# Two transformer layers with windowed attention, pooling mix and gated FFN

A Trainium2 kernel in Tile, and a series of changes to it. Each change is traced through the code, then its result is given.

The kernel runs two layers over 1024 rows in two halves of 512; each layer mixes windowed attention with moving-average pooling and then runs a gated feed-forward part. Most large products are made of three F32R matmuls on high and low parts (`split`, `mm3`) that accumulate in PSUM banks of the tags `acc`, `msc` and `pv`. Side work such as attention groups, pooling and conditioning sums is written as Python generators, which `weave` issues between the matmuls of a main stream whenever their `due` falls behind the count of issued columns. Tile places the semaphores and gives each tag its slots; the pools `mix`, `up` and `down` use the same SBUF bytes one after the other through `region`. A read is ordered after a write only if the code issues the write first, so the interleaving done by `weave` and `finish_off` is part of correctness.

## The inputs

The reference program's inputs, by name, type and shape:

~~~text
x: float32 [1, 1024, 1024]
c: float32 [1, 1024]
positions: int32 [1, 1024]
ada_w: float32 [2, 1024, 6144]
ada_b: float32 [2, 6144]
w_in: float32 [2, 1024, 1280]
b_in: float32 [2, 1280]
sinks: float32 [2, 8]
pool_w: float32 [2, 4, 128, 128]
pool_scale: float32 [2, 512]
w_out: float32 [2, 1024, 1024]
w_gate: float32 [2, 1024, 2816]
w_up: float32 [2, 1024, 2816]
w_down: float32 [2, 2816, 1024]
g_pre_mix: float32 [2, 1024]
g_post_mix: float32 [2, 1024]
g_pre_ffn: float32 [2, 1024]
g_post_ffn: float32 [2, 1024]
~~~

## The kernel

This version passes the check below. Parts that the changes do not touch are left out, as marked.

~~~python
import math
from contextlib import ExitStack
import numpy as np
import concourse.bass as bass
import concourse.tile as tile
from concourse import mybir
from concourse.masks import make_identity
from concourse._compat import with_exitstack
F32 = mybir.dt.float32
F32R = mybir.dt.float32r
BF16 = mybir.dt.bfloat16
I32 = mybir.dt.int32
AF = mybir.ActivationFunctionType
ALU = mybir.AluOpType
PSUM = bass.MemoryType.PSUM
DRAM = bass.MemoryType.DRAM
P = 128
S = 1024
D = 1024
DEPTH = 2
NH = 8
NKV = 2
GRP = NH // NKV
HD = 64
ATT = NH * HD
KVW = NKV * HD
QK = ATT + KVW
QKV = ATT + 2 * KVW
POOLW = D - ATT
INW = QKV + POOLW
DFF = 2816
NFF = DFF // P
NPAIR = NFF // 2
KD = D // P
T = 512
NT = T // P
NHALF = S // T
WINDOWS = (2, 4, 8, 16)
HALO = 16
STEP = 12 * T
SW = 192
UW = 576
EPS = 1e-6
THETA = 500000.0
ROT = HD // 4
RH = ROT // 2
NEG = -1e30
SCALE = HD ** -0.5
RSQRT_MAGIC = 1597463007.0
ROUND_MAGIC = 12582912.0
def two_pi_parts():
    parts, rest = [], 2.0 * math.pi
    for _ in range(6):
        step = 2.0 ** (math.floor(math.log2(rest)) - 5)
        part = math.floor(rest / step) * step
        parts.append(part)
        rest -= part
    parts.append(float(np.float32(rest)))
    return parts
# ... lines 60 to 82 left out
):
    nc = tc.nc
    const = ctx.enter_context(tc.tile_pool(name="const", bufs=1))
    small = ctx.enter_context(tc.tile_pool(name="small", bufs=1))
    sb = ctx.enter_context(tc.tile_pool(name="sb", bufs=1))
    ps = ctx.enter_context(tc.tile_pool(name="ps", bufs=1, space=PSUM))
    dr = ctx.enter_context(tc.tile_pool(name="dr", bufs=1, space=DRAM))
    const.tile([P, 32], F32, name="fill")
    ident_r = const.tile([P, P], F32R, name="ident")
    const.tile([P, 56], F32, name="fill2")
    SMALL = dict(junk=1, st=9, rs=8, ss=4, halo=8, rows=1, cols=2, colp=4, sk=2)
    SHARED = dict(hT=8, fn=4, raw=2, hi=3, lo=3, sa=2, sb=2, ar=2, ada=1, ph=3, G=1)
    REGIONS = dict(
        mix=dict(cfa=2, cfb=2, qkv=5, bqkv=1, uT=4, pt=2, vz=5, qT=1, pth=4, pwh=1, pwl=1),
        up=dict(t2=8, t1=8, t3=8, b22=8, t4=8),
        down=dict(one_b21=1, two_b21=5, one_b12=1, two_b12=5, one_b22=1, two_b22=5, bh=5, bl=2),
    )
    now = {}
    def region(name):
        if "pool" in now:
            now.pop("pool").release()
        if name:
            now.update(name=name, pool=tc.alloc_tile_pool(name=name, bufs=1, reuse_waits="tile"))
    def t_(tag, shape, dt=F32):
        if tag in SMALL:
            return small.tile(shape, dt, tag=tag, name=tag, bufs=SMALL[tag])
        if tag in SHARED:
            return sb.tile(shape, dt, tag=tag, name=tag, bufs=SHARED[tag])
        return now["pool"].tile(shape, dt, tag=tag, name=tag, bufs=REGIONS[now["name"]][tag])
    WIDE = dict(raw=2048, hi=1024, lo=1024)
    def part(tag, n=512):
        tile_, used = now.get(tag, (None, WIDE[tag]))
        if used + n > WIDE[tag]:
            tile_, used = t_(tag, [P, WIDE[tag]], F32 if tag == "raw" else F32R), 0
        now[tag] = (tile_, used + n)
        return tile_[:, used : used + n]
    region("mix")
    def acc_bank():
        return ps.tile([P, 512], F32, tag="acc", name="acc", bufs=4)
    def msc_bank():
        return ps.tile([P, 512], F32, tag="msc", name="msc", bufs=3)
    eye = t_("G", [P, D])[:, :P]
    make_identity(nc, eye)
    NB = S // P
    pos_i = const.tile([P, NB], I32, name="pos_i")
    nc.gpsimd.dma_start(pos_i, positions[0].rearrange("(t p) -> p t", p=P))
    ones_r = const.tile([P, 1], F32R, name="ones_r")
    picks = const.tile([P, 7], F32R, name="picks")
    c_raw = const.tile([P, KD], F32, name="c_raw")
    c_act = const.tile([P, KD], F32, name="c_act")
    ident_made = nc.vector.tensor_copy(ident_r, eye)
    ident = ident_r.bitcast(F32)
    ones = t_("pt", [P, P])
    nc.vector.memset(ones, 1.0)
    nc.vector.tensor_copy(ones_r, ones[:, 0:1])
    ones = ones_r.bitcast(F32)
    pick_row = t_("pth", [P, 7])
    nc.vector.memset(pick_row, 0.0)
    nc.vector.memset(pick_row[:, 3:4], 1.0)
    nc.vector.tensor_copy(picks, pick_row)
    own = const.tile([P, P], F32, name="own")
    nc.gpsimd.memset(own, 1.0)
    nc.gpsimd.affine_select(
        out=own, in_=own, pattern=[[-1, P]], compare_op=ALU.is_ge,
        fill=0.0, base=0, channel_multiplier=1,
    )
    tpos = const.tile([P, HALO], I32, name="tpos")
    nc.gpsimd.iota(tpos, pattern=[[1, HALO]], base=1, channel_multiplier=0)
    rcnt = const.tile([P, len(WINDOWS), HALO], F32, name="rcnt")
# ... lines 152 to 157 left out
    cos_t = const.tile([P, NB, ROT], F32, name="cos_t")
    sin_t = const.tile([P, NB, ROT], F32, name="sin_t")
    ang = t_("pt", [P, NB, RH])
    turns = t_("pt", [P, NB, RH])
    pos_f = const.tile([P, NB], F32, name="pos_f")
# ... lines 163 to 182 left out
    def rotary_tables(prev):
        for table in (sin_t, cos_t):
            after(nc.scalar.activation(table, table, AF.Sin), prev)
    recent = {}
    def split(hi, lo, src):
        a = nc.scalar.activation(hi, src, AF.Copy)
        v = nc.vector.tensor_sub(lo, src, hi.bitcast(F32))
        for ins, prev in zip((a, v), recent.get("hold", ())):
            after(ins, prev)
        recent["cast"], recent["split"] = a, v
    def weight(*srcs):
        raw = part("raw")
        for psl, view, src in srcs:
            dst = raw[psl]
            if view:
                dst = dst.rearrange("p (a b) -> p a b", a=view)
            nc.sync.dma_start(dst, src)
        hi, lo = part("hi"), part("lo")
        split(hi, lo, raw)
        return hi, lo
    def after(ins, prev):
        tc.add_manual_dep(
            ins.ins, prev.ins.name,
            mybir.DependencyInfo(mybir.DependencyClass.NoSync, mybir.DependencyReason.DATA),
            reason="order on the same engine",
        )
    def one_ahead(makers):
        makers = iter(makers)
        held = [next(makers)()]
        def ask():
            now_ = held.pop()
            for make in makers:
                held.append(make())
                break
            return now_
        return ask
    ALLP = slice(0, P)
    tiles = [slice(t * P, (t + 1) * P) for t in range(NT)]
    issued = [0.0]
    DONE = float("inf")
    def mm(dst, lhs, rhs, start, stop):
        issued[0] += math.prod(dst.shape[1:])
        return nc.tensor.matmul(dst, lhs, rhs, start=start, stop=stop)
    def turn(dst, src, eye_):
        issued[0] += 2 * math.prod(dst.shape[1:])
        return nc.tensor.transpose(dst, src, eye_)
    def mm3(dst, lh, ll, rh, rl, first, last, prev=None):
        ins = mm(dst, lh, rh, first, False)
        if prev is not None:
            after(ins, prev)
        mm(dst, lh, rl, False, False)
        return mm(dst, ll, rh, False, last)
    class Chain:
        def __init__(self, steps, begin=0.0):
            self.steps, self.due = steps, issued[0] + begin * STEP
        def step(self):
            gap = next(self.steps, None)
            self.due = DONE if gap is None else issued[0] + gap * STEP
    class Chains:
        def __init__(self, steps, begin, period):
            self.rest, self.live = list(steps), []
            self.begin, self.period = issued[0] + begin * STEP, period
        @property
        def due(self):
            return min([c.due for c in self.live] + [self.begin if self.rest else DONE])
        def step(self):
            if self.rest and self.due == self.begin:
                self.live.append(Chain(self.rest.pop(0)))
                self.begin = max(self.begin, issued[0]) + self.period * STEP
            else:
                min(self.live, key=lambda c: c.due).step()
                self.live = [c for c in self.live if c.due < DONE]
    def weave(main, *sides):
        for _ in main:
            while sides:
                first = min(sides, key=lambda c: c.due)
                if first.due > issued[0]:
                    break
                first.step()
    def finish_off(*sides):
        while (first := min(sides, key=lambda c: c.due)).due < DONE:
            first.step()
# ... lines 265 to 278 left out
    def ada_sum(l, n0, got, whole=False):
        src = ada_w[l].rearrange("(p j) n -> p j n", j=KD)
        acc, ws = None, []
        for j in range(0, KD + 2, 2):
# ... lines 283 to 292 left out
            if j < KD:
                for i in (j, j + 1):
                    w = t_("ar", [P, 512])
                    nc.sync.dma_start(w, src[:, i, n0 : n0 + 512])
                    ws.append(w)
                yield
        if whole:
            got.append(acc)
        else:
            got += [t_("ph", [P, 512], F32R), t_("ph", [P, 512], F32R)]
            split(*got, acc)
        yield
    NROW = 6 * KD + 2 * KD + 4 + 4
    def load_col_rows(l):
        rows = t_("rows", [P, P])[:NROW]
        r = 0
        for src, n in (
            (ada_b[l], 6 * KD), (g_pre_mix[l], KD), (g_pre_ffn[l], KD),
            (pool_scale[l], 4), (b_in[l, QKV:INW], 4),
        ):
            nc.sync.dma_start(rows[r : r + n, :], src.rearrange("(r p) -> r p", p=P))
            r += n
        return rows
    def cols_of(rows):
        bank = msc_bank()
        nc.tensor.transpose(bank[:, :NROW], rows, ident[:NROW, :NROW])
        cols = t_("cols", [P, NROW])
        nc.vector.tensor_copy(cols, bank[:, :NROW])
        return cols
    FIRST_BLOCKS = (
# ... lines 323 to 351 left out
    def ada_first_row(ws):
        bank = msc_bank()[0:1, : ws[0].shape[1]]
        for j in range(KD):
            nc.tensor.matmul(bank, c_act[:, j : j + 1], ws[j], start=j == 0, stop=j == KD - 1)
        row = t_("ar", [P, 512])[0:1, : ws[0].shape[1]]
        recent["row"] = nc.scalar.activation(row, bank, AF.Copy)
        return row
    def ada_first_ab(b, acc, cols, ab):
        k0, nk = FIRST_BLOCKS[b][:2]
        bank = msc_bank()
# ... lines 362 to 370 left out
        ada_scale(ab, 0, o, cols)
    def ada_scale(ab, sub, o, cols):
        g0 = 6 * KD + sub * KD
        nc.vector.scalar_tensor_tensor(
            ab[:, 0, o], ab[:, 0, o], 1.0, cols[:, g0 + o.start : g0 + o.stop], op0=ALU.add, op1=ALU.mult
        )
    def ada_pair(l, sub, cols, ab):
        held = {}
        def close(r, hi, lo):
# ... lines 380 to 403 left out
        ]
    def ada_columns(l, sub, cols, ab):
        def close(r, acc):
            bank = msc_bank()
# ... lines 408 to 423 left out
    def ada_gate(l, sub):
        gates[l, sub] = row = dr.tile([1, D], F32, tag="gate", name="gate", bufs=2 * DEPTH)
# ... lines 426 to 442 left out
    def load_gate(l, sub):
        G = t_("G", [P, D])
        nc.sync.dma_start(G, gates[l, sub].to_broadcast([P, D]))
        return G
    ADA = KD // 2 + 1
    def ada_flow(jobs, ring, gap):
        ws = [(l, n0, j) for l, n0, _ in jobs for j in range(KD)]
        def load(i):
            if i < len(ws):
                l, n0, j = ws[i]
                src = ada_w[l].rearrange("(p j) n -> p j n", j=KD)
                nc.sync.dma_start(ring[i % len(ring)], src[:, j, n0 : n0 + 512])
# ... lines 455 to 477 left out
    CLOSE = 2.0
    def closing(close, got):
        yield from close(*got) or ()
    def ada_stream(jobs):
        for l, n0, close, *whole in jobs:
            got = []
            yield from ada_sum(l, n0, got, *whole)
            yield from close(*got) or ()
# ... lines 486 to 488 left out
    def square_sum(ss, t, i, src):
        junk = t_("junk", [P, 512], BF16)
        recent["square"] = nc.scalar.activation(
            junk, src, AF.Square, accum_out=ss[:, 2 * t + i : 2 * t + i + 1]
        )
    def inv_rms(ss):
        n = ss.shape[1] // 2
        sm = t_("rs", [P, 8])
        nc.vector.tensor_reduce(
            sm[:, :n], ss.rearrange("p (t i) -> p t i", i=2), axis=mybir.AxisListType.X, op=ALU.add
        )
        return rsqrt_mean(sm[:, :n], n)
    def square_sum_v(ss, t, i, src, junk):
        ins = nc.vector.tensor_tensor_reduce(
            out=junk, in0=src, in1=src, scale=1.0, scalar=0.0, op0=ALU.mult, op1=ALU.add,
            accum_out=ss[:, 2 * t + i : 2 * t + i + 1],
        )
        after(ins, ident_made)
    def stats(xs, ss, ts=range(NT), junk=None):
        for t in ts:
            for i in range(2):
# ... lines 510 to 514 left out
        return inv_rms(ss) if ts[-1] == NT - 1 else None
    def normalise(xs, rstd, into=None, cs=slice(0, D), hold=None):
        xs = [xt[:, cs] for xt in xs]
        into = [xt[:, cs] for xt in into] if into else xs
# ... lines 519 to 526 left out
    def pre_norm_raw(k, ab, prev, xs, hf=None, bank=None):
        if bank is None:
            bank = transposed(k, prev, xs)
        hf = part("raw") if hf is None else hf
        scale, shift = ab[:, 0, k : k + 1], ab[:, 1, k : k + 1]
        nc.scalar.activation(hf, bank, AF.Identity, bias=shift, scale=scale)
        return hf
# ... lines 534 to 541 left out
    def pre_norm_piece(k, ab, prev, xs, keep=None, hf=None, bank=None):
        hf = pre_norm_raw(k, ab, prev, xs, hf, bank)
        if keep is not None:
            nc.sync.dma_start(keep, hf)
        both = t_("hT", [P, 2 * T], F32R)
        hi, lo = both[:, 0:T], both[:, T : 2 * T]
        split(hi, lo, hf)
        return hi, lo
    def wide_tiles(tag):
        xs = []
        for _ in range(NT // 2):
            big = t_(tag, [P, 4, T]).rearrange("p (t i) n -> p t (i n)", t=2)
            xs += [big[:, i, :] for i in range(2)]
        return xs
    def load_residual(h, tag="cfa"):
        xs = wide_tiles(tag)
        for t in range(NT):
            nc.sync.dma_start(xs[t], spill[h][t * P : (t + 1) * P, :])
        return xs
    def post_norm(h, fn, ss, xs):
        rstd = inv_rms(ss)
        yield
        new = dr.tile([T, D], F32, tag=f"x{h}", name=f"x{h}", bufs=2)
# ... lines 565 to 577 left out
    def scaled_add(fn, rstd, G, xt):
        nc.vector.scalar_tensor_tensor(fn, fn, rstd, G, op0=ALU.mult, op1=ALU.mult)
        nc.vector.tensor_add(fn, fn, xt)
    def post_ffn(h, fn, ss, G, into=None):
        rstd = inv_rms(ss)
        new = dr.tile([T, D], F32, tag=f"x{h}", name=f"x{h}", bufs=2)
# ... lines 584 to 596 left out
        yield
    def inv_rms_ahead(s0, ahead):
        a, r, y, z = (t_("rs", [P, 8])[:, :1] for _ in range(4))
        nc.vector.scalar_tensor_tensor(a, s0, 1.0 / D, ahead, op0=ALU.mult, op1=ALU.add)
# ... lines 601 to 605 left out
        return y
    def finish(h, t, fn, ss, G, xt=None, ahead=None):
        rstd = inv_rms(ss[:, 2 * t : 2 * t + 2]) if xt is None else inv_rms_ahead(ss[:, 2 * t : 2 * t + 1], ahead)
        rows = slice(t * P, (t + 1) * P)
        for i in range(2):
            cs = slice(i * 512, (i + 1) * 512)
            if xt is None:
                x_ = t_("ar", [P, 512])
                nc.sync.dma_start(x_, spill[h][rows, cs])
                scaled_add(fn[t][:, cs], rstd, G[:, cs], x_)
            else:
                nc.vector.scalar_tensor_tensor(
                    fn[t][:, cs], fn[t][:, cs], rstd, xt[:, cs], op0=ALU.mult, op1=ALU.add
                )
            nc.sync.dma_start(out[0, h * T + rows.start : h * T + rows.stop, cs], fn[t][:, cs])
    def natural_proj(fn, left, wsrc, ss, G, last):
        K = len(left)
        lows = {}
        for nh in range(2):
            cs = slice(nh * 512, (nh + 1) * 512)
            banks = [acc_bank() for _ in range(NT)]
            for k in range(K):
                if nh == 0 and k == K - GRP:
                    finish_off(last)
                wh, wl = weight(*wsrc(k, nh))
                lh = part("hi")
                if k in lows:
                    ll = lows[k]
                    nc.scalar.activation(lh, left[k], AF.Copy)
                else:
                    if nh == 0 and k < 6:
                        lows[k] = t_("uT" if k < 4 else "pt", [P, UW], F32R)[:, :T]
                    ll = lows[k] if k in lows else part("lo")
                    split(lh, ll, left[k])
                for t in range(NT):
                    mm3(banks[t], lh[:, tiles[t]], ll[:, tiles[t]], wh, wl, k == 0, k == K - 1)
                    if k == K - 1:
                        square_sum(ss, t, nh, banks[t])
                        nc.vector.tensor_mul(fn[t][:, cs], banks[t], G[:, cs])
                    yield
    def run(stream, steps=0, *others):
        others = [[o, n, 0] for o, n in others]
        i = 0
        for _ in stream:
            i += 1
            for o in others:
                while o[2] * steps < o[1] * i:
                    o[2] += 1
                    next(o[0], None)
    def drain(stream):
        for _ in stream:
            pass
    halos = {}
    attn = {}
    def kv_rows(l, k):
        return weight(
            (ALLP, 2, w_in[l, k * P : (k + 2) * P, ATT:QKV].rearrange("(a p) n -> p a n", p=P))
        )
    def q_rows(l, k):
        return weight((ALLP, None, w_in[l, k * P : (k + 1) * P, 0:ATT]))
    def u_rows(l, k):
        return weight((ALLP, None, w_in[l, k * P : (k + 1) * P, QKV:INW]))
    def all_rows(rows, l, step=1):
        return [lambda k=k: rows(l, k) for k in range(0, KD, step)]
    def kv_pass(l, hT, par, qkvs, ask, pairs=None, fine=False):
        banks = pairs or [acc_bank() for _ in range(2)]
        dsts = [banks[t // 2][:, t % 2 * 256 : t % 2 * 256 + 256] for t in range(NT)]
# ... lines 673 to 688 left out
        for t in range(NT):
            nc.vector.tensor_add(qkvs[t][:, ATT:QKV], dsts[t], par["bq"][:, ATT:QKV])
    def q_pass(l, hT, par, qkvs, ask, first=None, fine=False):
        banks = [acc_bank() for _ in range(NT)]
        ends = []
# ... lines 694 to 713 left out
        for t in range(NT):
# ... lines 715 to 718 left out
            yield
    def u_pass(l, h, hT, cols, uts, piece_read, ask):
        banks = [acc_bank() for _ in range(4)]
        ends = []
        for k in range(KD):
            wh, wl = ask()
            if k >= KD - 2:
                ends.append((k, wh, wl))
                continue
            for g in range(4):
                sl = slice(g * P, (g + 1) * P)
                ins = mm3(banks[g], wh[:, sl], wl[:, sl], *hT[k], k == 0, False)
                yield
            piece_read(k, ins)
            yield
        for g in range(4):
            sl = slice(g * P, (g + 1) * P)
            for k, wh, wl in ends:
                ins = mm3(banks[g], wh[:, sl], wl[:, sl], *hT[k], False, k == KD - 1)
            ut = t_("uT", [P, UW])[:, : HALO + T]
            c0 = 6 * KD + 2 * KD + 4 + g
            nc.scalar.activation(ut[:, HALO:], banks[g], AF.Identity, bias=cols[:, c0 : c0 + 1])
            if h == 0:
                nc.gpsimd.memset(ut[:, 0:HALO], 0.0)
                halo = t_("halo", [P, HALO])
                nc.gpsimd.tensor_copy(halo, ut[:, T : T + HALO])
                halos[g] = halo
            else:
                nc.gpsimd.tensor_copy(ut[:, 0:HALO], halos[g])
            uts.append(ut)
            yield
        later.extend(lambda k=k: piece_read(k, ins) for k, _, _ in ends)
    def att_rotary(blk, qkv, room):
        rot = qkv[:, 0:QK].rearrange("p (n d) -> p n d", d=HD)
        both = rot[:, :, 0:ROT].rearrange("p n (o d) -> p n o d", o=2)
        nr = NH + NKV
        cb, sbc = (
            tab[:, blk : blk + 1, :].rearrange("p b (o d) -> p b o d", o=2).to_broadcast([P, nr, 2, RH])
            for tab in (cos_t, sin_t)
        )
        tmp = room[:, : 2 * nr * RH].rearrange("p (n o d) -> p n o d", n=nr, o=2)
        nc.vector.tensor_mul(tmp, both[:, :, ::-1, :], sbc)
        nc.vector.tensor_mul(both, both, cb)
        nc.vector.tensor_add(both, both, tmp)
    def att_vals(blk, qkv):
        vh = t_("vz", [P, 3, HD], F32R)
        vl = t_("vz", [P, 3, HD], F32R)
        for v in (vh, vl):
            nc.gpsimd.tensor_copy(v[:, 1, :], picks[:, 0:1].bitcast(F32).to_broadcast([P, HD]))
        vsrc = qkv[:, QK:QKV].rearrange("p (n d) -> p n d", d=HD)
        nc.scalar.activation(vh[:, 0:3:2, :], vsrc, AF.Copy)
        nc.vector.tensor_sub(vl[:, 0:3:2, :], vsrc, vh[:, 0:3:2, :].bitcast(F32))
        attn["v", blk] = (vh, vl)
    def att_keys(blk, qkv):
        stk = part("hi").rearrange("p (n o d) -> p n o d", n=NKV, o=4)
        hi, lo = stk[:, :, 0:4:3, :], stk[:, :, 1:3, :]
        ksrc = qkv[:, ATT:QK].rearrange("p (n o d) -> p n o d", n=NKV, o=1).to_broadcast([P, NKV, 2, HD])
        nc.scalar.activation(hi, ksrc, AF.Copy)
        nc.vector.tensor_sub(lo, ksrc, hi.bitcast(F32))
        return stk
    def att_keys_turned(blk, stk):
        bank = msc_bank()
        for n in range(NKV):
            for o in range(2):
                i = 2 * n + o
# ... lines 784 to 791 left out
        if blk + 1 < NB:
            nxt = t_("sa", [P, NKV * 2, 2 * P], F32R)
            nc.scalar.activation(nxt[:, :, 0:P], bv, AF.Copy)
            attn["k", blk + 1] = nxt
    def att_queries(n, qkv):
        stk = part("hi").rearrange("p (i o d) -> p i o d", i=GRP, o=2)
        qsrc = qkv[:, n * GRP * HD : (n + 1) * GRP * HD].rearrange("p (i d) -> p i d", d=HD)
        nc.scalar.activation(stk[:, :, 0, :], qsrc, AF.Copy)
        nc.vector.tensor_sub(stk[:, :, 1, :], qsrc, stk[:, :, 0, :].bitcast(F32))
        return stk
# ... lines 802 to 811 left out
    def att_seen(blk):
        return slice(0 if blk else P, 2 * P)
    def att_scores(blk, u, qT, kT, S):
        bank = msc_bank()
        cs = att_seen(blk)
        for ii in range(2):
            dst = bank[:, ii * 2 * P : (ii + 1) * 2 * P][:, cs]
            q = qT[:, (2 * u + ii) * P : (2 * u + ii + 1) * P]
            mm(dst, q, kT[0][:, cs], True, False)
            mm(dst, q, kT[1][:, cs], False, True)
        both = bank.rearrange("p (i o k) -> p i o k", i=2, o=2)
        dst = S[:, 2 * u : 2 * u + 2, 0:P]
        if blk:
            nc.scalar.activation(dst, both[:, :, 0, :], AF.Copy)
        else:
            nc.gpsimd.memset(dst, NEG)
        seen = own.bitcast(I32).rearrange("p (o k) -> p o k", o=1).to_broadcast([P, 2, P])
        nc.vector.copy_predicated(dst, seen, both[:, :, 1, :])
    def att_max(S):
        mx = t_("st", [P, 8])[:, :GRP]
        nc.vector.tensor_reduce(mx, S, axis=mybir.AxisListType.X, op=ALU.max)
        nc.vector.tensor_scalar(mx, mx, -SCALE, None, op0=ALU.mult)
        return mx
    def att_softmax(S, nm, on_act):
        sm = t_("st", [P, 8])[:, :GRP]
        es = t_("st", [P, 8])[:, :GRP]
        for i in range(GRP):
            nc.scalar.activation(
                S[:, i, :], S[:, i, :], AF.Exp, bias=nm[:, i : i + 1], scale=SCALE, accum_out=sm[:, i : i + 1]
            )
        nc.vector.reciprocal(es, sm)
        if on_act:
            nc.scalar.activation(S[:, 0, 0:P], S[:, 0, 0:P], AF.Copy, scale=es[:, 0:1])
            nc.scalar.activation(S[:, 1, 0:P], S[:, 1, 0:P], AF.Copy, scale=es[:, 1:2])
        rest = slice(2 if on_act else 0, GRP)
        n = rest.stop - rest.start
        nc.vector.tensor_mul(
            S[:, rest, 0:P], S[:, rest, 0:P],
            es[:, rest].rearrange("p (i o) -> p i o", o=1).to_broadcast([P, n, P]),
        )
    def att_probs(blk, S):
        bank = msc_bank()
        for i in range(GRP):
            turn(bank[:, i * P : (i + 1) * P], S[:, i, 0:P], ident)
        seen = [t_("pth", [P, 512], F32R) for _ in range(2)]
        split(*seen, bank)
        views = [r.rearrange("p (i q) -> p i q", i=GRP) for r in seen]
        if not blk:
            for v in views:
                nc.gpsimd.affine_select(
                    out=v, in_=v, pattern=[[0, GRP], [1, P]], compare_op=ALU.is_ge,
                    fill=0.0, base=0, channel_multiplier=-1,
                )
            return [None, seen]
        here = [t_("pth", [P, 512], F32R) for _ in range(2)]
        for v, r in zip(views, here):
            nc.gpsimd.affine_select(
                out=r.rearrange("p (i q) -> p i q", i=GRP), in_=v, pattern=[[0, GRP], [1, P]],
                compare_op=ALU.is_ge, fill=0.0, base=0, channel_multiplier=-1,
            )
        for v in views:
            nc.gpsimd.affine_select(
                out=v, in_=v, pattern=[[0, GRP], [-1, P]], compare_op=ALU.is_gt,
                fill=0.0, base=0, channel_multiplier=1,
            )
        return [seen, here]
    def att_values(blk, n, probs, cat, t):
        if n == 0:
            attn["pv"] = ps.tile([P, 512], F32, tag="pv", name="pv", bufs=1)
        pv = attn["pv"]
        for ck in (1, 0) if blk else (1,):
            vh, vl = attn["v", blk - 1 + ck]
            vs = slice(n, n + 2)
            opening = n == 0 and ck == 1
            closing = n == NKV - 1 and ck == (0 if blk else 1)
            ins = mm3(
                pv, vh[:, vs].rearrange("p a d -> p (a d)"), vl[:, vs].rearrange("p a d -> p (a d)"),
                *probs[ck], opening, closing, None if opening else attn["open"],
            )
            if opening:
                attn["open"] = ins
        if n == NKV - 1:
            nc.scalar.activation(
                cat[:, :, t * P : (t + 1) * P], pv.rearrange("p (j q) -> p j q", j=GRP), AF.Copy
            )
    ATT_STEPS = NT * NKV * 4 + 3
    def attention(h, qkvs, sink, cat, begin, period):
        def group(t, n):
            blk = h * NT + t
            both = t_("sb", [P, D])
            S = both[:, : GRP * SW].rearrange("p (i k) -> p i k", i=GRP)[:, :, : P + 1]
            room = both[:, GRP * SW :]
            keys = None
            if n == 0:
                if t == 0:
                    att_rotary(blk, qkvs[t], room)
                keys = att_keys(blk, qkvs[t])
            queries = att_queries(n, qkvs[t])
            if n == 0 and t + 1 < NT:
                att_rotary(blk + 1, qkvs[t + 1], room)
            hs = slice(n * GRP, (n + 1) * GRP)
            nc.gpsimd.tensor_copy(S[:, :, P : P + 1], sink[:, hs].rearrange("p (i o) -> p i o", o=1))
            yield LEADS[0]
            if keys is not None:
                att_keys_turned(blk, keys)
            qT = att_queries_turned(queries)
            yield LEADS[1]
            kT = attn["k", blk]
            for u in range(GRP // 2):
                att_scores(blk, u, qT, (kT[:, 2 * n], kT[:, 2 * n + 1]), S)
                if u == 0:
                    yield LEADS[2]
            att_softmax(S, att_max(S), h == 0)
            yield LEADS[3]
            probs = att_probs(blk, S)
            if n == 0:
                att_vals(blk, qkvs[t])
            yield LEADS[4]
            att_values(blk, n, probs, cat, t)
        return Chains([group(t, n) for t in range(NT) for n in range(NKV)], begin, period)
    LEADS = (0.8, 0.8, 0.25, 3.2, 2.2)
    POOL_STEPS = len(WINDOWS) + 1
    def pool_mix(l, h, uts, cols, cat):
        raw = part("raw")
        nc.sync.dma_start(raw.rearrange("p (g d) -> p g d", g=4), pool_w[l].rearrange("g c d -> c g d"))
        pwh, pwl = (t_(tag, [P, 512], F32R) for tag in ("pwh", "pwl"))
        split(pwh, pwl, raw)
        def mapped(g, hi, lo_):
            bank = msc_bank()
            sl = slice(g * P, (g + 1) * P)
            mm3(bank, pwh[:, sl], pwl[:, sl], hi, lo_, True, True)
            sc = cols[:, 8 * KD + g : 8 * KD + g + 1]
            nc.scalar.activation(cat[:, g, :], bank, AF.Copy, scale=sc)
        late = None
        for g, w in enumerate(WINDOWS):
            u = uts[g]
            cur, width = u, 1
            n = HALO + T
            while width < w:
                nxt = t_("pt", [P, UW])[:, : HALO + T]
                lo = 2 * width - 1
                nc.vector.tensor_add(nxt[:, lo:n], cur[:, lo:n], cur[:, lo - width : n - width])
                cur = nxt
                width *= 2
            pooled = t_("pt", [P, UW])[:, : HALO + T][:, :T]
            nc.vector.scalar_tensor_tensor(
                pooled, cur[:, HALO:n], 1.0 / w, u[:, HALO:n], op0=ALU.mult, op1=ALU.subtract
            )
            if h == 0:
                head = pooled[:, 0:HALO]
                nc.vector.tensor_mul(head, cur[:, HALO : 2 * HALO], rcnt[:, g, :])
                nc.vector.tensor_sub(head, head, u[:, HALO : 2 * HALO])
            hi, lo_ = t_("uT", [P, UW], F32R)[:, :T], part("lo")
            split(hi, lo_, pooled)
            if late:
                mapped(*late)
            late = (g, hi, lo_)
            yield 2.0 if h else 3.0
        mapped(*late)
    def mix_out(l, cats, G, last):
        order = [*range(GRP, KD), *range(GRP)]
        left = [cats[k // 4][:, k % 4, :] for k in order]
        def wsrc(i, nh):
            k = order[i]
            cs = slice(nh * 512, (nh + 1) * 512)
            if k < GRP:
                return (
                    (slice(0, HD), None, w_out[l, k * HD : (k + 1) * HD, cs]),
                    (slice(HD, P), None, w_out[l, (GRP + k) * HD : (GRP + k + 1) * HD, cs]),
                )
            return ((ALLP, None, w_out[l, k * P : (k + 1) * P, cs]),)
        fn = [t_("fn", [P, D]) for _ in range(NT)]
        ss = t_("ss", [P, 8])
        return fn, ss, natural_proj(fn, left, wsrc, ss, G, last)
    HK = KD // 2
    B11, B12, B21, B22, T1, T2, T3, T4 = "b11", "b12", "b21", "b22", "t1", "t2", "t3", "t4"
    LEFTS = ("a11", "a12", "a22", "s1", "s2", "s3", "s4")
    def up_right():
        return {
            name: [
                [t_(name, [P, T], F32R) for _ in range(2)] for _ in range(HK)
            ]
            for name in (T2, T1, T3, B22, T4)
        }
    def up_sums(k, f0, f1, low, ops):
        b11, b21 = (t_("ar", [P, T]) for _ in range(2))
        for b, kk in ((b11, k), (b21, k + HK)):
# ... lines 999 to 1015 left out
    def up_rows(w, l, kh, c0, c1):
        return w[l, kh * HK * P : (kh + 1) * HK * P, c0 * P : c1 * P].rearrange("(a p) n -> p a n", p=P)
    def halves_of(pair):
        return pair[:, 0:512], pair[:, 512:1024]
    def gated(dst, g, u):
        nc.scalar.activation(g, g, AF.Silu)
        nc.vector.tensor_mul(dst, g, u)
    def up_firsts(l, pairs, ops, kept, xs, room=None):
        jobs = [(p, kh) for p in pairs for kh in range(2)]
        def operand(p, kh):
            raw, hi, lo = part("raw", 1024), part("hi", 1024), part("lo", 1024)
            for half, w in zip(halves_of(raw), (w_gate, w_up)):
                nc.sync.dma_start(half.rearrange("p (a b) -> p a b", b=P), up_rows(w, l, kh, 2 * p, 2 * p + 1))
            split(hi, lo, raw)
            return hi, lo
# ... lines 1031 to 1060 left out
    def up_pair(l, p, ops, kept, xs):
# ... lines 1062 to 1068 left out
        X, C, U, E = (t_(tag, [P, D]) for tag in ("fn", "sa", "fn", "sb"))
# ... lines 1070 to 1073 left out
        def times(src, right):
            hi, lo = part("hi", 1024), part("lo", 1024)
            split(*(d.rearrange("p (a b) -> p a b", b=P) for d in (hi, lo)), src)
            return double(hi, lo, ops[right])
        def added(dst, banks, src):
            for m, bank in enumerate(banks):
                nc.vector.tensor_add(halves_of(dst)[m], bank, halves_of(src)[m])
        def keep(name, src):
            nc.sync.dma_start(kept[name][:, p, :], src)
# ... lines 1083 to 1125 left out
    DOWN_GROUPS = [(0, 1)] + [(p, p + 2) for p in range(1, NPAIR, 2)]
# ... lines 1127 to 1145 left out
    def down_prelude(wd, kept):
        left = left_of(kept["a11"], *DOWN_GROUPS[0], 0, T)
        right = t_("ph", [P, 512], F32R), t_("ph", [P, 512], F32R)
        split(*right, wd[B11][0][:, 0, :])
        return left, right
    def down(l, wd, load, kept, fn, ended, last, prelude):
        (c11, c12), (c21, c22) = [[[c[:, i * 512 : (i + 1) * 512] for c in fn[h]] for i in range(2)] for h in range(2)]
        b11, b21, b12, b22 = (wd[n] for n in (B11, B21, B12, B22))
        def combine(dst, a, b):
            def sums(g):
                nc.vector.tensor_sub(dst[g], a[g], b[g])
                return dst[g]
            return sums
        def add(dst, a, b):
            nc.vector.tensor_add(dst, a, b)
        def copy(dst, src):
            nc.scalar.activation(dst, src, AF.Copy)
        def e1(t, bank):
            copy(c21[t], bank)
        def e2(t, bank):
            add(c11[t], bank, c21[t])
        def e5(t, bank):
            copy(c22[t], bank)
        def e6(t, bank):
            add(c21[t], bank, c21[t])
            add(c22[t], c22[t], c21[t])
        def e3(t, bank):
            add(c12[t], bank, c22[t])
        def e7(t, bank):
            add(c22[t], bank, c22[t])
            add(c21[t], bank, c21[t])
        def e4(t, bank):
            add(c21[t], bank, c21[t])
# ... lines 1179 to 1245 left out
    state = {}
    def layer_cols(l, rows=None):
        return dict(cols=cols_of(rows or load_col_rows(l)), abm=t_("colp", [P, 2, KD]), abf=t_("colp", [P, 2, KD]))
    def layer_rows(l, d):
# ... lines 1250 to 1261 left out
    pv = ps.tile([P, 512], F32, tag="pv", name="pv", bufs=1)
# ... lines 1263 to 1266 left out
    FIRST_COLS = (slice(0, P), slice(P, 2 * P), slice(2 * P, D))
# ... lines 1268 to 1285 left out
    def second_piece():
        first_pieces(1)
        rest.extend((recent["cast"], recent["split"]))
# ... lines 1289 to 1324 left out
    FIRST = (3, NPAIR - 3)
    for l in range(DEPTH):
# ... lines 1327 to 1329 left out
        pieces = {}
        def piece_read(k, ins):
            pieces[k] = pre_norm_piece(k, par["abm"], ins, xs1)
        qkvs = {h: [] for h in range(NHALF)}
# ... lines 1334 to 1336 left out
        def dense0():
            yield from q_pass(l, hts[0], par, qkvs[0], ask) if l else queries0
            yield from kv_pass(l, hts[0], par, qkvs[0], ask) if l else keys0
# ... lines 1340 to 1349 left out
        def gate_flow():
            one, two = ada_gate(l, 0)
            yield from ada_flow([one], [cats[0][1][:, i, :] for i in range(4)], 1.8)
            while 1 not in cats:
                yield 0.5
            yield from ada_flow([two], [cats[1][1][:, i, :] for i in range(4)], 1.8)
        gate = Chain(gate_flow())
        att = attention(0, qkvs[0], par["sink"], cats[0][0], 0.5, 3.8)
        def dense():
            yield from u_pass(l, 0, hts[0], cols, uts[0], piece_read, ask)
            pool.due = issued[0] + 1.5 * STEP
            cats[1] = (t_("cfb", [P, 4, T]), t_("cfb", [P, 4, T]))
            yield from q_pass(l, pieces, par, qkvs[1], ask, None, True)
            yield from kv_pass(l, pieces, par, qkvs[1], ask, None, True)
        pool = Chain(pool_mix(l, 0, uts[0], cols, cats[0][1]), DONE)
        weave(dense(), att, pool, gate)
        finish_off(pool, gate)
        G = load_gate(l, 0)
        fn, ss, out0 = mix_out(l, cats[0], G, att)
        late = att
        att = attention(1, qkvs[1], par["sink"], cats[1][0], 14.0, 4.2)
        ring = [cats[1][1][:, i, :] for i in range(4)]
        pair = Chain(ada_flow(ada_pair(l, 1, par["cols"], par["abf"]), ring, 0.9))
        weave(out0, late, att, pair)
        finish_off(late)
        res0 = load_residual(0)
        kept0 = dr.tile([KD, P, T], F32, tag="h0", name="h0", bufs=DEPTH)
        hts0 = []
        def first_half():
            for _ in post_norm(0, fn, ss, res0):
                yield 0.5
            while pair.due < DONE:
                yield 0.5
            yield 2.5
            for k in range(KD):
                hts0.append(pre_norm_piece(k, par["abf"], None, fn, kept0[k]))
                yield 0.5
        ops = {}
        kept = {
            n: dr.tile([P, NPAIR, 512], F32, tag=f"keep{n}", name=f"keep{n}", bufs=DEPTH) for n in LEFTS
        }
        firsts_x = dr.tile([sum(FIRST), P, 1024], F32, tag="firsts", name="firsts", bufs=DEPTH)
        firsts = [
            up_firsts(l, pairs, ops, kept, firsts_x, room)
            for pairs, room in ((range(FIRST[0]), "cfa"), (range(FIRST[0], sum(FIRST)), None))
        ]
        pre = Chain(first_half())
        ask1 = one_ahead(all_rows(u_rows, l))
        pool = Chain(pool_mix(l, 1, uts[1], cols, cats[1][1]), DONE)
        def dense1():
            for i, _ in enumerate(u_pass(l, 1, pieces, cols, uts[1], lambda k, ins: None, ask1)):
                if i == 26:
                    next(firsts[0])
                yield
            pool.due = issued[0] + 1.5 * STEP
            while len(hts0) < HK:
                pre.step()
            ops[B11] = hts0[:HK]
            for i, _ in enumerate(firsts[0]):
                if i == 2 * HK - 1:
                    while len(hts0) < KD:
                        pre.step()
                    ops[B21] = hts0[HK:]
                yield
        weave(dense1(), att, pair, pre, pool)
        finish_off(pool)
        xs = load_residual(1)
        fn, ss, out1 = mix_out(l, cats[1], G, att)
        weave(out1, att)
        next(firsts[1])
        by_hand.__exit__(None, None, None)
        def second_norm():
            yield from post_norm(1, fn, ss, xs)
            region("up")
            ops.update(up_right())
            for k in range(HK):
                f0, f1 = (
                    pre_norm_raw(kk, par["abf"], None, fn, part_)
                    for kk, part_ in zip((k, k + HK), halves_of(t_("sa", [P, 2 * T])))
                )
                up_sums(k, f0, f1, kept0, ops)
                yield
# ... lines 1432 to 1449 left out
        G = load_gate(l, 1)
# ... lines 1451 to 1502 left out
_INS = [
# ... lines 1504 to 1506 left out
_OUTS = [((1, S, D), "float32")]
def build(arrays):
# ... lines 1509 to 1511 left out
    for name in _INS:
        a = arrays[f"in_{name}_dram"]
        args.append(
            nc.dram_tensor(f"in_{name}_dram", a.shape, mybir.dt.from_np(a.dtype), kind="ExternalInput").ap()
        )
    for i, (shape, dtype) in enumerate(_OUTS):
        dt = mybir.dt.from_np(np.dtype(dtype))
        args.append(nc.dram_tensor(f"out_{i}_dram", shape, dt, kind="ExternalOutput").ap())
# ... lines 1520 to 1522 left out
def kernel(**inputs):
    from concourse.bass_utils import run_bass_kernel_spmd as _run
    arrays = {f"in_{name}_dram": np.ascontiguousarray(inputs[name]) for name in _INS}
    nc = build(arrays)
    r = _run(nc, [arrays], core_ids=[0])
    return r.results[0]["out_0_dram"]
~~~

## The check

Each version is built for the chip and then run in the instruction-level simulator with its race detector on. The run must end, and the outputs must be finite and agree with the reference within bounds. A version can fail by a data race (a PSUM bank conflict among them), a semaphore race, a deadlock, NaN or inf, wrong values, a read of memory that it has not written, or a refusal by the build. The simulator fills memory that was never written with NaN and refuses most reads of bytes that still belong to an earlier tile. Tile gives a tile its slot at its first write; tiles of one tag take their slots in the order in which the code first writes them, while other ready work may be reordered; a deadlock over slots is found when the kernel is built.

## Change 1, to the kernel above

This one passes the check and is taken as given; some later changes start from it.

~~~diff
--- before.py
+++ after.py
@@ -38,7 +38,6 @@
 WINDOWS = (2, 4, 8, 16)
 HALO = 16
 STEP = 12 * T
-SW = 192
 UW = 576
 EPS = 1e-6
 THETA = 500000.0
@@ -87,9 +86,6 @@
     sb = ctx.enter_context(tc.tile_pool(name="sb", bufs=1))
     ps = ctx.enter_context(tc.tile_pool(name="ps", bufs=1, space=PSUM))
     dr = ctx.enter_context(tc.tile_pool(name="dr", bufs=1, space=DRAM))
-    const.tile([P, 32], F32, name="fill")
-    ident_r = const.tile([P, P], F32R, name="ident")
-    const.tile([P, 56], F32, name="fill2")
     SMALL = dict(junk=1, st=9, rs=8, ss=4, halo=8, rows=1, cols=2, colp=4, sk=2)
     SHARED = dict(hT=8, fn=4, raw=2, hi=3, lo=3, sa=2, sb=2, ar=2, ada=1, ph=3, G=1)
     REGIONS = dict(
@@ -130,6 +126,7 @@
     picks = const.tile([P, 7], F32R, name="picks")
     c_raw = const.tile([P, KD], F32, name="c_raw")
     c_act = const.tile([P, KD], F32, name="c_act")
+    ident_r = const.tile([P, P], F32R, name="ident")
     ident_made = nc.vector.tensor_copy(ident_r, eye)
     ident = ident_r.bitcast(F32)
     ones = t_("pt", [P, P])
@@ -304,7 +301,7 @@
         yield
     NROW = 6 * KD + 2 * KD + 4 + 4
     def load_col_rows(l):
-        rows = t_("rows", [P, P])[:NROW]
+        rows = t_("ar", [P, 512])[:NROW, :P]
         r = 0
         for src, n in (
             (ada_b[l], 6 * KD), (g_pre_mix[l], KD), (g_pre_ffn[l], KD),
@@ -655,6 +652,8 @@
     def drain(stream):
         for _ in stream:
             pass
+    vz_zero = const.tile([P, HD], F32, name="vz_zero")
+    nc.vector.memset(vz_zero, 0.0)
     halos = {}
     attn = {}
     def kv_rows(l, k):
@@ -764,7 +763,7 @@
         vh = t_("vz", [P, 3, HD], F32R)
         vl = t_("vz", [P, 3, HD], F32R)
         for v in (vh, vl):
-            nc.gpsimd.tensor_copy(v[:, 1, :], picks[:, 0:1].bitcast(F32).to_broadcast([P, HD]))
+            nc.gpsimd.tensor_copy(v[:, 1, :], vz_zero)
         vsrc = qkv[:, QK:QKV].rearrange("p (n d) -> p n d", d=HD)
         nc.scalar.activation(vh[:, 0:3:2, :], vsrc, AF.Copy)
         nc.vector.tensor_sub(vl[:, 0:3:2, :], vsrc, vh[:, 0:3:2, :].bitcast(F32))
@@ -899,8 +898,8 @@
         def group(t, n):
             blk = h * NT + t
             both = t_("sb", [P, D])
-            S = both[:, : GRP * SW].rearrange("p (i k) -> p i k", i=GRP)[:, :, : P + 1]
-            room = both[:, GRP * SW :]
+            S = both[:, : GRP * (P + 1)].rearrange("p (i k) -> p i k", i=GRP)
+            room = both[:, GRP * (P + 1) :]
             keys = None
             if n == 0:
                 if t == 0:
~~~

## Change 2, on top of change 1

~~~diff
--- before.py
+++ after.py
@@ -301,7 +301,7 @@
         yield
     NROW = 6 * KD + 2 * KD + 4 + 4
     def load_col_rows(l):
-        rows = t_("ar", [P, 512])[:NROW, :P]
+        rows = t_("rows", [P, P])[:NROW]
         r = 0
         for src, n in (
             (ada_b[l], 6 * KD), (g_pre_mix[l], KD), (g_pre_ffn[l], KD),
@@ -615,15 +615,13 @@
                     fn[t][:, cs], fn[t][:, cs], rstd, xt[:, cs], op0=ALU.mult, op1=ALU.add
                 )
             nc.sync.dma_start(out[0, h * T + rows.start : h * T + rows.stop, cs], fn[t][:, cs])
-    def natural_proj(fn, left, wsrc, ss, G, last):
+    def natural_proj(fn, left, wsrc, ss, G):
         K = len(left)
         lows = {}
         for nh in range(2):
             cs = slice(nh * 512, (nh + 1) * 512)
             banks = [acc_bank() for _ in range(NT)]
             for k in range(K):
-                if nh == 0 and k == K - GRP:
-                    finish_off(last)
                 wh, wl = weight(*wsrc(k, nh))
                 lh = part("hi")
                 if k in lows:
@@ -967,7 +965,7 @@
             late = (g, hi, lo_)
             yield 2.0 if h else 3.0
         mapped(*late)
-    def mix_out(l, cats, G, last):
+    def mix_out(l, cats, G):
         order = [*range(GRP, KD), *range(GRP)]
         left = [cats[k // 4][:, k % 4, :] for k in order]
         def wsrc(i, nh):
@@ -981,7 +979,7 @@
             return ((ALLP, None, w_out[l, k * P : (k + 1) * P, cs]),)
         fn = [t_("fn", [P, D]) for _ in range(NT)]
         ss = t_("ss", [P, 8])
-        return fn, ss, natural_proj(fn, left, wsrc, ss, G, last)
+        return fn, ss, natural_proj(fn, left, wsrc, ss, G)
     HK = KD // 2
     B11, B12, B21, B22, T1, T2, T3, T4 = "b11", "b12", "b21", "b22", "t1", "t2", "t3", "t4"
     LEFTS = ("a11", "a12", "a22", "s1", "s2", "s3", "s4")
@@ -1364,7 +1362,7 @@
         weave(dense(), att, pool, gate)
         finish_off(pool, gate)
         G = load_gate(l, 0)
-        fn, ss, out0 = mix_out(l, cats[0], G, att)
+        fn, ss, out0 = mix_out(l, cats[0], G)
         late = att
         att = attention(1, qkvs[1], par["sink"], cats[1][0], 14.0, 4.2)
         ring = [cats[1][1][:, i, :] for i in range(4)]
@@ -1379,9 +1377,11 @@
                 yield 0.5
             while pair.due < DONE:
                 yield 0.5
-            yield 2.5
+            yield 1.0
             for k in range(KD):
                 hts0.append(pre_norm_piece(k, par["abf"], None, fn, kept0[k]))
+                if k == KD - 3:
+                    next(firsts[0])
                 yield 0.5
         ops = {}
         kept = {
@@ -1394,26 +1394,14 @@
         ]
         pre = Chain(first_half())
         ask1 = one_ahead(all_rows(u_rows, l))
-        pool = Chain(pool_mix(l, 1, uts[1], cols, cats[1][1]), DONE)
-        def dense1():
-            for i, _ in enumerate(u_pass(l, 1, pieces, cols, uts[1], lambda k, ins: None, ask1)):
-                if i == 26:
-                    next(firsts[0])
-                yield
-            pool.due = issued[0] + 1.5 * STEP
-            while len(hts0) < HK:
-                pre.step()
-            ops[B11] = hts0[:HK]
-            for i, _ in enumerate(firsts[0]):
-                if i == 2 * HK - 1:
-                    while len(hts0) < KD:
-                        pre.step()
-                    ops[B21] = hts0[HK:]
-                yield
-        weave(dense1(), att, pair, pre, pool)
+        weave(u_pass(l, 1, pieces, cols, uts[1], lambda k, ins: None, ask1), att, pair, pre)
+        pool = Chain(pool_mix(l, 1, uts[1], cols, cats[1][1]), 1.5)
+        finish_off(pair, pre)
+        ops.update({B11: hts0[:HK], B21: hts0[HK:]})
+        weave(firsts[0], att, pool)
         finish_off(pool)
         xs = load_residual(1)
-        fn, ss, out1 = mix_out(l, cats[1], G, att)
+        fn, ss, out1 = mix_out(l, cats[1], G)
         weave(out1, att)
         next(firsts[1])
         by_hand.__exit__(None, None, None)
~~~

The change drops `finish_off(last)` from `natural_proj`, runs the second `u_pass` before `firsts[0]`, takes the first step of `firsts[0]` inside `first_half`, and gives `rows` its own tag. Two things are to be checked: whether every attention write to `cats[h][0]` is issued before `natural_proj` reads it, and whether the `raw`, `hi` and `lo` slots taken by that first step are freed before work ahead needs them.

Columns 384 to 511 of `cats[0][0]` are written only by `att_values` in the last of eight groups. `Chains` starts that group no sooner than 0.5 + 7 × 3.8 = 27.1 `STEP`. Its `LEADS` add 7.25 and its own transposes and scores 0.67, which makes 35.0. A start or step also slips to the next check in `weave`, and `max(self.begin, issued[0])` carries the slips on. `order` makes `left[4]` the first read of `cats[0][0]`. Up to there the clock counts 20 for `dense`, 4 for `out0`, 8.7 for attention, 1 for `pool` and 1.3 for eight transposed pieces, 35.0 with the conditioning chains left aside, against 35.0 plus the slips. `finish_off(late)` stands only after the whole weave.

`split(lh, ll, left[4])` therefore reads 512 columns with no write issued for the last 128. Those bytes of the slot still belong to its earlier tile, so the read is refused; a chip would multiply stale data.

The step inside `first_half` comes later in the code. One `operand` takes one of three `hi` slots, one of three `lo` slots and half a `raw` tile, leaving two `hi` and two `lo` slots for the 512-column weights.

Verdict: it reads memory that it has not written, or goes out of bounds.

Result: the version read memory that it had not written, or went out of bounds.

~~~text
RuntimeError: Attempt to read data for sbuf tensor cfa_714 (id: 112) accessed memory that's potentially conflicting with
  - cfa_421 (line 107, id: 75)
~~~

## Change 3, on top of change 1

~~~diff
--- before.py
+++ after.py
@@ -301,7 +301,7 @@
         yield
     NROW = 6 * KD + 2 * KD + 4 + 4
     def load_col_rows(l):
-        rows = t_("ar", [P, 512])[:NROW, :P]
+        rows = t_("rows", [P, P])[:NROW]
         r = 0
         for src, n in (
             (ada_b[l], 6 * KD), (g_pre_mix[l], KD), (g_pre_ffn[l], KD),
@@ -831,7 +831,7 @@
         nc.vector.tensor_reduce(mx, S, axis=mybir.AxisListType.X, op=ALU.max)
         nc.vector.tensor_scalar(mx, mx, -SCALE, None, op0=ALU.mult)
         return mx
-    def att_softmax(S, nm, on_act):
+    def att_softmax(S, nm):
         sm = t_("st", [P, 8])[:, :GRP]
         es = t_("st", [P, 8])[:, :GRP]
         for i in range(GRP):
@@ -839,14 +839,8 @@
                 S[:, i, :], S[:, i, :], AF.Exp, bias=nm[:, i : i + 1], scale=SCALE, accum_out=sm[:, i : i + 1]
             )
         nc.vector.reciprocal(es, sm)
-        if on_act:
-            nc.scalar.activation(S[:, 0, 0:P], S[:, 0, 0:P], AF.Copy, scale=es[:, 0:1])
-            nc.scalar.activation(S[:, 1, 0:P], S[:, 1, 0:P], AF.Copy, scale=es[:, 1:2])
-        rest = slice(2 if on_act else 0, GRP)
-        n = rest.stop - rest.start
         nc.vector.tensor_mul(
-            S[:, rest, 0:P], S[:, rest, 0:P],
-            es[:, rest].rearrange("p (i o) -> p i o", o=1).to_broadcast([P, n, P]),
+            S[:, :, 0:P], S[:, :, 0:P], es.rearrange("p (i o) -> p i o", o=1).to_broadcast([P, GRP, P])
         )
     def att_probs(blk, S):
         bank = msc_bank()
@@ -920,7 +914,7 @@
                 att_scores(blk, u, qT, (kT[:, 2 * n], kT[:, 2 * n + 1]), S)
                 if u == 0:
                     yield LEADS[2]
-            att_softmax(S, att_max(S), h == 0)
+            att_softmax(S, att_max(S))
             yield LEADS[3]
             probs = att_probs(blk, S)
             if n == 0:
~~~

The change scales all four heads' probabilities with one `nc.vector.tensor_mul` in both halves, drops `on_act`, and puts the column rows back under the `rows` tag. Two things are to be checked: whether that multiply gives each head's `P` columns of `S` their own column of `es`, and whether the single `rows` slot is released by `cols_of` before the next `load_col_rows` needs it.

Each of the four `AF.Exp` activations puts its row sum into its own column of `sm`, and `reciprocal` turns these into the four columns of `es`. `es.rearrange("p (i o) -> p i o", o=1).to_broadcast([P, GRP, P])` repeats column `i` over 128 positions, while `S[:, :, 0:P]` walks four rows of 128. Head `i` therefore meets `es[:, i]`. Index 128, the sink, is already in the sum, and `att_probs` transposes only `S[:, i, 0:P]`. Tile orders the multiply after the reciprocal and the transposes after the multiply. `S` and `es` both start at partition 0, so the different-quadrant hazard on the Trainium skill's page "VectorE: DVE Perf Modes" does not arise.

`rows` has one slot in `SMALL`. Five copies fill its 72 used rows, and one instruction reads them, the transpose in `cols_of`. That transpose needs the copies, `ident` and an `msc` bank; its result goes to `cols`, with two slots for two layers. Nothing it needs is another `rows` tile, so it runs, and the next `load_col_rows` gets the slot.

Verdict: it passes the check.

Result: the version passed the check.

## Change 4, to the kernel above

~~~diff
--- before.py
+++ after.py
@@ -90,10 +90,10 @@
     const.tile([P, 32], F32, name="fill")
     ident_r = const.tile([P, P], F32R, name="ident")
     const.tile([P, 56], F32, name="fill2")
-    SMALL = dict(junk=1, st=9, rs=8, ss=4, halo=8, rows=1, cols=2, colp=4, sk=2)
+    SMALL = dict(junk=1, st=9, rs=8, ss=4, halo=4, cols=2, colp=4, sk=2)
     SHARED = dict(hT=8, fn=4, raw=2, hi=3, lo=3, sa=2, sb=2, ar=2, ada=1, ph=3, G=1)
     REGIONS = dict(
-        mix=dict(cfa=2, cfb=2, qkv=5, bqkv=1, uT=4, pt=2, vz=5, qT=1, pth=4, pwh=1, pwl=1),
+        mix=dict(cfa=2, cfb=2, qkv=5, bqkv=1, uT=4, pt=2, vz=4, dz=2, qT=1, pth=4, pwh=1, pwl=1),
         up=dict(t2=8, t1=8, t3=8, b22=8, t4=8),
         down=dict(one_b21=1, two_b21=5, one_b12=1, two_b12=5, one_b22=1, two_b22=5, bh=5, bl=2),
     )
@@ -304,7 +304,7 @@
         yield
     NROW = 6 * KD + 2 * KD + 4 + 4
     def load_col_rows(l):
-        rows = t_("rows", [P, P])[:NROW]
+        rows = t_("ar", [P, 512])[:NROW, :P]
         r = 0
         for src, n in (
             (ada_b[l], 6 * KD), (g_pre_mix[l], KD), (g_pre_ffn[l], KD),
@@ -760,15 +760,15 @@
         nc.vector.tensor_mul(tmp, both[:, :, ::-1, :], sbc)
         nc.vector.tensor_mul(both, both, cb)
         nc.vector.tensor_add(both, both, tmp)
-    def att_vals(blk, qkv):
-        vh = t_("vz", [P, 3, HD], F32R)
-        vl = t_("vz", [P, 3, HD], F32R)
+    def att_vals(tag, src):
+        vh = t_(tag, [P, 3, HD], F32R)
+        vl = t_(tag, [P, 3, HD], F32R)
         for v in (vh, vl):
             nc.gpsimd.tensor_copy(v[:, 1, :], picks[:, 0:1].bitcast(F32).to_broadcast([P, HD]))
-        vsrc = qkv[:, QK:QKV].rearrange("p (n d) -> p n d", d=HD)
+        vsrc = src.rearrange("p (n d) -> p n d", d=HD)
         nc.scalar.activation(vh[:, 0:3:2, :], vsrc, AF.Copy)
         nc.vector.tensor_sub(vl[:, 0:3:2, :], vsrc, vh[:, 0:3:2, :].bitcast(F32))
-        attn["v", blk] = (vh, vl)
+        return vh, vl
     def att_keys(blk, qkv):
         stk = part("hi").rearrange("p (n o d) -> p n o d", n=NKV, o=4)
         hi, lo = stk[:, :, 0:4:3, :], stk[:, :, 1:3, :]
@@ -855,42 +855,24 @@
             turn(bank[:, i * P : (i + 1) * P], S[:, i, 0:P], ident)
         seen = [t_("pth", [P, 512], F32R) for _ in range(2)]
         split(*seen, bank)
-        views = [r.rearrange("p (i q) -> p i q", i=GRP) for r in seen]
         if not blk:
-            for v in views:
-                nc.gpsimd.affine_select(
-                    out=v, in_=v, pattern=[[0, GRP], [1, P]], compare_op=ALU.is_ge,
-                    fill=0.0, base=0, channel_multiplier=-1,
-                )
-            return [None, seen]
+            return [seen]
         here = [t_("pth", [P, 512], F32R) for _ in range(2)]
-        for v, r in zip(views, here):
+        for v, r in zip(seen, here):
             nc.gpsimd.affine_select(
-                out=r.rearrange("p (i q) -> p i q", i=GRP), in_=v, pattern=[[0, GRP], [1, P]],
-                compare_op=ALU.is_ge, fill=0.0, base=0, channel_multiplier=-1,
-            )
-        for v in views:
-            nc.gpsimd.affine_select(
-                out=v, in_=v, pattern=[[0, GRP], [-1, P]], compare_op=ALU.is_gt,
-                fill=0.0, base=0, channel_multiplier=1,
+                out=r.rearrange("p (i q) -> p i q", i=GRP), in_=v.rearrange("p (i q) -> p i q", i=GRP),
+                pattern=[[0, GRP], [1, P]], compare_op=ALU.is_ge, fill=0.0, base=0, channel_multiplier=-1,
             )
         return [seen, here]
-    def att_values(blk, n, probs, cat, t):
-        if n == 0:
+    def att_values(n, vals, probs, opening, closing, cat, t):
+        if opening:
             attn["pv"] = ps.tile([P, 512], F32, tag="pv", name="pv", bufs=1)
         pv = attn["pv"]
-        for ck in (1, 0) if blk else (1,):
-            vh, vl = attn["v", blk - 1 + ck]
-            vs = slice(n, n + 2)
-            opening = n == 0 and ck == 1
-            closing = n == NKV - 1 and ck == (0 if blk else 1)
-            ins = mm3(
-                pv, vh[:, vs].rearrange("p a d -> p (a d)"), vl[:, vs].rearrange("p a d -> p (a d)"),
-                *probs[ck], opening, closing, None if opening else attn["open"],
-            )
-            if opening:
-                attn["open"] = ins
-        if n == NKV - 1:
+        vh, vl = (v[:, n : n + 2].rearrange("p a d -> p (a d)") for v in vals)
+        ins = mm3(pv, vh, vl, *probs, opening, closing, None if opening else attn["open"])
+        if opening:
+            attn["open"] = ins
+        if closing:
             nc.scalar.activation(
                 cat[:, :, t * P : (t + 1) * P], pv.rearrange("p (j q) -> p j q", j=GRP), AF.Copy
             )
@@ -900,15 +882,19 @@
             blk = h * NT + t
             both = t_("sb", [P, D])
             S = both[:, : GRP * SW].rearrange("p (i k) -> p i k", i=GRP)[:, :, : P + 1]
-            room = both[:, GRP * SW :]
+            step = both[:, GRP * SW : GRP * SW + KVW]
             keys = None
             if n == 0:
                 if t == 0:
-                    att_rotary(blk, qkvs[t], room)
+                    att_rotary(blk, qkvs[t], both)
                 keys = att_keys(blk, qkvs[t])
             queries = att_queries(n, qkvs[t])
             if n == 0 and t + 1 < NT:
-                att_rotary(blk + 1, qkvs[t + 1], room)
+                att_rotary(blk + 1, qkvs[t + 1], both)
+            if n == 0:
+                if blk:
+                    nc.gpsimd.tensor_sub(step, qkvs[t][:, QK:QKV], attn["raw"])
+                attn["raw"] = qkvs[t][:, QK:QKV]
             hs = slice(n * GRP, (n + 1) * GRP)
             nc.gpsimd.tensor_copy(S[:, :, P : P + 1], sink[:, hs].rearrange("p (i o) -> p i o", o=1))
             yield LEADS[0]
@@ -925,11 +911,16 @@
             yield LEADS[3]
             probs = att_probs(blk, S)
             if n == 0:
-                att_vals(blk, qkvs[t])
-            yield LEADS[4]
-            att_values(blk, n, probs, cat, t)
+                if blk:
+                    attn["vals", blk] = [attn["v"], att_vals("dz", step)]
+                attn["v"] = att_vals("vz", qkvs[t][:, QK:QKV])
+                attn["vals", blk] = attn.get(("vals", blk)) or [attn["v"]]
+            parts = list(zip(attn["vals", blk], probs))
+            for i, (vals, prob) in enumerate(parts):
+                yield LEADS[4 + i]
+                att_values(n, vals, prob, n + i == 0, n == NKV - 1 and i == len(parts) - 1, cat, t)
         return Chains([group(t, n) for t in range(NT) for n in range(NKV)], begin, period)
-    LEADS = (0.8, 0.8, 0.25, 3.2, 2.2)
+    LEADS = (0.8, 0.8, 0.25, 3.2, 1.2, 0.8)
     POOL_STEPS = len(WINDOWS) + 1
     def pool_mix(l, h, uts, cols, cat):
         raw = part("raw")
~~~

The change computes attention values from the unmasked `seen` with the previous block's values plus `here` with a value difference in `dz`, resizes `halo` and `vz`, and loads the column rows into an `ar` tile. Two things are to be checked: whether `attn["vals", blk]` names the current layer's tiles for that block whenever `att_values` reads it, and whether the `vz` and `dz` slots are freed before the next `att_vals` needs them.

`attn` is created once, before `for l in range(DEPTH)`. For `blk` above 0 the `if blk:` branch stores a fresh list before `attn.get(("vals", blk))` looks. For `blk` 0 nothing is stored first, so in layer 1 the lookup returns layer 0's list. Layer 0's `vh` and `vl` of block 0 then have their last reader in layer 1's `att_values`.

These two tiles keep two of the four `vz` slots. Layer 0's attention gets by on the other pair, because each block after block 0 reads the `vz` of the block before it and a `dz`, never its own `vz`, for its values. But `vz` lies in the `mix` pool, and `second_norm` calls `region("up")`. The 5 × 4 × 2 = 40 tiles of `up_right`, 2 KiB each, take over those bytes and wait tile by tile (`reuse_waits="tile"`).

The first `up_sums` fills both `ar` slots with `b11` and `b21`, a sum whose `ops` tile lies on the held `vz` bytes cannot be written, and the next `up_sums` waits for `ar`. Layer 0's feed-forward part waits for `vz`, `vz` for layer 1's attention, and that attention for layer 0's feed-forward output.

Verdict: it deadlocks.

Result: the version deadlocked.

~~~text
DeadlockException: Deadlock detected!
Tile ar_4376 (needed by I-4378, InstDMACopy from kernel.py::990) is waiting for a slot of tag 'ar' (without tag= or offset=, a tile's tag is its name) of pool 'sb' (bufs=2); all of that tag's slots are held by ar_4301, ar_4302.
Tile fn_4713 (needed by I-4717, InstDMACopy from kernel.py::1062) is waiting for a slot of tag 'fn' (without tag= or offset=, a tile's tag is its name) of pool 'sb' (bufs=4); all of that tag's slots are held by fn_3505, fn_3506, fn_3507, fn_3508.
Tile sa_4440 (needed by I-4446, InstActivation from kernel.py::532) is waiting for a slot of tag 'sa' (without tag= or offset=, a tile's tag is its name) of pool 'sb' (bufs=2); all of that tag's slots are held by sa_4288, sa_4363.
[cut]
~~~
